# A change to a kernel

A Trainium2 kernel in Tile for eight cores. Each change is traced through the code before it is run; then its result is given, and at the end why.

## The inputs

From the reference program:

~~~python
D_MODEL = 1024
BATCH = 1
SEQ = 512
DEPTH = 2
CHUNK = 64
EPS = 1e-6
HEAD_DIM = 64
H_A = D_MODEL // (2 * HEAD_DIM)
A_PREV_CHUNKS = 8
MAX_REL_DIST = 256
H_B = D_MODEL // (2 * HEAD_DIM)
H_B_KV = H_B // 4
B_WINDOW = 128
B_PREV_CHUNKS = B_WINDOW // CHUNK
ATTN_PROJ = 3 * H_A * HEAD_DIM + H_B * HEAD_DIM + 2 * H_B_KV * HEAD_DIM
D_INNER = 2 * D_MODEL
SSM_HEAD_DIM = 64
SSM_HEADS = D_INNER // SSM_HEAD_DIM
SSM_GROUPS = 4
SSM_STATE = 128
SSM_CONV = 4
SSD_CHUNK = 64
SSM_CONV_CH = D_INNER + 2 * SSM_GROUPS * SSM_STATE
SSM_PROJ = D_INNER + SSM_CONV_CH + SSM_HEADS
D_FF = ((8 * D_MODEL // 3 + 127) // 128) * 128
FFN_CONV = 3
kernel_name = "chunk_causal_hybrid_attn_ssd_convffn"
_drawn_inputs = setup_float32
def setup_float32(seed: int = 0) -> dict:
    key = jax.random.key(0)
    ks = jax.random.split(key, 24)
    n_even, n_odd = (DEPTH + 1) // 2, DEPTH // 2
    nrm = lambda k, shape, scale: jax.random.normal(k, shape, jnp.float32) * scale
    dt0 = jnp.exp(jax.random.uniform(ks[15], (n_odd, SSM_HEADS), jnp.float32,
                                     np.log(1e-3), np.log(1e-1)))
    return {
        "x": nrm(ks[0], (BATCH, SEQ, D_MODEL), 1.0),
        "norm_mix": 1.0 + nrm(ks[1], (DEPTH, D_MODEL), 0.05),
        "norm_ffn": 1.0 + nrm(ks[2], (DEPTH, D_MODEL), 0.05),
        "attn_w_in": nrm(ks[3], (n_even, D_MODEL, ATTN_PROJ), D_MODEL ** -0.5),
        "attn_w_out": nrm(ks[4], (n_even, (H_A + H_B) * HEAD_DIM, D_MODEL), ((H_A + H_B) * HEAD_DIM) ** -0.5),
        "relpos_table": nrm(ks[5], (n_even, H_A, 2 * MAX_REL_DIST + 1), 0.2),
        "q_norm_a": 1.0 + nrm(ks[6], (n_even, HEAD_DIM), 0.05),
        "k_norm_a": 1.0 + nrm(ks[7], (n_even, HEAD_DIM), 0.05),
        "q_norm_b": 1.0 + nrm(ks[8], (n_even, HEAD_DIM), 0.05),
        "k_norm_b": 1.0 + nrm(ks[9], (n_even, HEAD_DIM), 0.05),
        "sinks": nrm(ks[10], (n_even, H_B), 0.5),
        "ssm_w_in": nrm(ks[11], (n_odd, D_MODEL, SSM_PROJ), D_MODEL ** -0.5),
        "ssm_conv_w": nrm(ks[12], (n_odd, SSM_CONV, SSM_CONV_CH), SSM_CONV ** -0.5),
        "ssm_conv_b": nrm(ks[13], (n_odd, SSM_CONV_CH), 0.02),
        "ssm_dt_bias": dt0 + jnp.log(-jnp.expm1(-dt0)),
        "ssm_a_log": jnp.log(jax.random.uniform(ks[14], (n_odd, SSM_HEADS), jnp.float32, 1.0, 16.0)),
        "ssm_d": 1.0 + nrm(ks[16], (n_odd, SSM_HEADS), 0.1),
        "ssm_norm": 1.0 + nrm(ks[17], (n_odd, D_INNER), 0.05),
        "ssm_w_out": nrm(ks[18], (n_odd, D_INNER, D_MODEL), D_INNER ** -0.5),
        "ffn_w_in": nrm(ks[19], (DEPTH, D_MODEL, 2 * D_FF), D_MODEL ** -0.5),
        "ffn_conv_w": nrm(ks[20], (DEPTH, FFN_CONV, D_FF), FFN_CONV ** -0.5),
        "ffn_conv_b": nrm(ks[21], (DEPTH, D_FF), 0.02),
        "ffn_w_out": nrm(ks[22], (DEPTH, D_FF, D_MODEL), D_FF ** -0.5),
    }
def setup_float32(seed=0):
    import zlib
    import numpy as np
    out = dict(_drawn_inputs(seed))
    spreads = {}
    factors = {'q_norm_a': 8.0,
     'k_norm_a': 8.0,
     'q_norm_b': 5.695,
     'k_norm_b': 4.854,
     'sinks': 3.01,
     'ssm_conv_b': 2.855,
     'ffn_conv_b': 3.706,
     'relpos_table': 3.413}
    for name, (base, spread) in spreads.items():
        noise = np.random.default_rng([zlib.crc32(name.encode()), seed]).standard_normal(out[name].shape)
        drawn = base * np.exp(spread * noise) if base else spread * noise
        out[name] = __import__('jax').numpy.asarray(drawn.astype(out[name].dtype))
    for name, factor in factors.items():
        out[name] = (out[name] * factor).astype(out[name].dtype)
    return out
def setup_inputs():
    return {k: jnp.asarray(v).astype(jnp.bfloat16) for k, v in setup_float32(0).items()}
~~~

## The kernel

This version passes the check below. Parts that the changes do not touch are left out, as marked.

~~~python
import numpy as np
import ml_dtypes
from concourse import mybir
import concourse.bass as bass
AX = ("core_a", "core_b", "hbm")
F32 = mybir.dt.float32
FR_ = mybir.dt.float32r
BF = mybir.dt.bfloat16
AF = mybir.ActivationFunctionType
OP = mybir.AluOpType
NEG = -1.0e30
EPS = 1e-6
G8 = [list(range(8))]
S = 512
NB = 2
T = S // NB
NT = T // 128
def input_shard_spec():
    return {
        "attn_w_out": (None, None, AX),
        "relpos_table": (None, AX, None),
        "sinks": (None, AX),
        "ssm_dt_bias": (None, AX),
        "ssm_a_log": (None, AX),
        "ssm_d": (None, AX),
        "ssm_w_out": (None, None, AX),
        "ffn_w_out": (None, None, AX),
    }
def _consts():
    bf = ml_dtypes.bfloat16
    ident = np.eye(128, dtype=np.float32)
    flip = ident[::-1].copy()
    kl = np.arange(128)[:, None]
    c = np.arange(256)[None, :]
    arel = np.abs(c - kl).astype(np.float32)
    mb = np.zeros((128, 256), np.float32)
    mb[64:, 0:64] = NEG
    mb[:64, 192:256] = NEG
    causal = np.where(np.arange(128)[None, :] >= kl, 0.0, NEG).astype(np.float32)
    blk = np.zeros((128, 128), np.float32)
# ... lines 41 to 58 stand in the diff
    nc = tc.nc
    out = outs[0]
    PE, V, A, GP, SP = nc.tensor, nc.vector, nc.scalar, nc.gpsimd, nc.sync
    pid = SP.partition_id()
    pid4 = pid // 4
    pid2 = pid // 2
    cbn, cfn, sln = _consts()
    cb_d = nc.inline_tensor(cbn, name="cb_d")
    cf_d = nc.inline_tensor(cfn, name="cf_d")
    sl_d = nc.inline_tensor(sln, name="sl_d")
    ext_d = nc.dram_tensor("ext_d", [640], BF)
    A.preload_act_table_set("natural_log_exp_and_others")
    import contextlib
    st = contextlib.ExitStack()
    with st:
        W = st.enter_context(tc.sbuf_pool(name="wts", bufs=1))
        ps = st.enter_context(tc.psum_pool(name="ps", bufs=8))
        wk = st.enter_context(tc.sbuf_pool(name="wk", bufs=2))
        def pt(shape, dt=F32, name="ps"):
            return ps.tile(shape, dt, tag="ps", name=name)
        def mm(o, l, r, start, stop, **kw):
# ... lines 80 to 118 stand in the diff
        SP.dma_start(out=xo[:], in_=ins["x"][0, :, bass.ds(pid * 128, 128)].rearrange("(t p) d -> p t d", p=128))
        wo = W.tile([128, 8, 128], BF, name="wo")
        awo = ins["attn_w_out"]
        SP.dma_start(out=wo[0:64], in_=awo[0, 0:512, :].rearrange("(r p) c -> p r c", p=64))
        SP.dma_start(out=wo[64:128], in_=awo[0, 512:1024, :].rearrange("(r p) c -> p r c", p=64))
# ... lines 124 to 134 stand in the diff
            for j in range(2):
                SP.dma_start(out=wf[l][:, :, j * 352:(j + 1) * 352],
# ... lines 137 to 148 stand in the diff
            SP.dma_start(out=ws[:, :, o:o + n], in_=swi[0, :, bass.ds(off, n)].rearrange("(k p) c -> p k c", p=128))
            o += n
        sb = W.tile([1, 512], BF, name="sb")
        scb = ins["ssm_conv_b"]
# ... lines 153 to 170 stand in the diff
        V.tensor_copy(prm[:], pP[:, 0:66])
        g0 = prm[:, 0:8]
        wq = W.tile([128, 1], F32, name="wq")
        V.tensor_scalar(out=wq[:], in0=prm[:, 64:65], scalar1=0.125, scalar2=None, op0=OP.mult)
        wkk = prm[:, 65:66]
        pP2 = pt([128, 4])
        mm(pP2[:, 0:1], ones[0:1, :], snk[:, 0:1], True, True)
        onesf = W.tile([1, 128], F32, name="onesf")
        V.memset(onesf[:], 1.0)
        mm(pP2[:, 1:2], onesf[:], slp[:], True, True)
        ss = W.tile([128, 2], F32, name="ss")
        V.tensor_copy(ss[:], pP2[:, 0:2])
        sinkc = ss[:, 0:1]
        nslope = W.tile([128, 1], F32, name="nslope")
        V.tensor_scalar(out=nslope[:], in0=ss[:, 1:2], scalar1=-1.0, scalar2=None, op0=OP.mult)
        bB = W.tile([128, 256], BF, name="bB")
        V.scalar_tensor_tensor(out=bB[:], in0=arel, scalar=nslope[:], in1=maskb, op0=OP.mult, op1=OP.add)
# ... lines 188 to 193 stand in the diff
            p = o_.shape[0]
            A.activation(o_, i_, AF.Ln, bias=epsc[0:p], scale=scale)
            A.activation(o_, o_, AF.Exp, scale=-0.5)
        xT = wk.tile([128, 8, S], BF, name="xT", tag="aall")
        x0 = W.tile([128, S], F32, name="x0")
        whi = wk.tile([128, 8, 256], BF, name="whi", tag="gat", bufs=3)
        wlo = wk.tile([128, 8, 256], BF, name="wlo", tag="gat", bufs=3)
# ... lines 201 to 207 stand in the diff
                PE.transpose(pX[:, k, :], xin[:, t, k * 128:(k + 1) * 128], ident)
            if t % 2 == 0:
                A.activation(xT[:, :, t * 128:(t + 1) * 128], pX[:], AF.Copy)
            else:
                V.tensor_copy(xT[:, :, t * 128:(t + 1) * 128], pX[:])
        pX = pt([128, 4, 128], BF)
# ... lines 214 to 220 stand in the diff
        xres = [xres1, x0, xres1]
        def collect(dst, src, pat, b):
            with tc.collective(replica_groups=G8, shared_outs=[dst], sems=1, stream=f"b{b}") as cc:
                (recv,) = cc.sems
                inc = cc.remote_dma_broadcast_einops(dst, src, remote_sem=recv, repeat=pat)
                cc.wait_inc(recv, inc, acquire=[dst])
        def attn_core(b):
            t0 = b * T
            tsl = slice(t0, t0 + T)
            rs, xsq = rstd_of(xT[:, :, tsl], True)
            pqk = pt([128, 2, T])
            for m in range(2):
                for k in range(8):
                    mm(pqk[:, m, :], whi[:, k, m * 128:(m + 1) * 128], xT[:, k, tsl], k == 0, False)
                    mm(pqk[:, m, :], wlo[:, k, m * 128:(m + 1) * 128], xT[:, k, tsl], False, k == 7)
            pv = pt([128, NT + 1, 128])
            for i in range(NT):
                for k in range(8):
                    mm(pv[:, i, :], xT[:, k, t0 + i * 128:t0 + (i + 1) * 128], wa[:, k, 256:384], k == 0, k == 7)
            for i in range(NT):
                for k in range(8):
                    mm(pv[:, NT, i:i + 1], xsq[:, k, i * 128:(i + 1) * 128], ones[:, 0:1], k == 0, k == 7)
            rsc = wk.tile([128, NT], F32, name="rsc")
            rsq(rsc[:], pv[:, NT, 0:NT], 1.0 / 1024)
            V.tensor_tensor(out=vT[:, b * NT:(b + 1) * NT, :], in0=pv[:, 0:NT, :], in1=rsc[:].unsqueeze(2).to_broadcast([128, NT, 128]), op=OP.mult)
            qk = wk.tile([128, 2, T], F32, name="qk", tag="f2", bufs=5)
            V.tensor_tensor(out=qk[:], in0=pqk[:], in1=rs[:].unsqueeze(1).to_broadcast([128, 2, T]), op=OP.mult)
            sqk = wk.tile([128, 2, T], BF, name="sqk")
            A.activation(sqk[:], qk[:], AF.Square)
            pms = pt([128, 2, T])
# ... lines 251 to 257 stand in the diff
            dgA = wk.tile([128, T], BF, name="dgA")
            dgB = wk.tile([128, T], BF, name="dgB")
            for i in range(i0, i1 + 1):
# ... lines 261 to 267 stand in the diff
                mx = wk.tile([128, 1], F32, name="mx", bufs=4)
                V.reduce_max(mx[:], pm[:, :n], axis=mybir.AxisListType.X)
                V.tensor_scalar(out=dgA[:, io:io + 128], in0=ident, scalar1=mx[:], scalar2=-1.0, op0=OP.mult, op1=OP.mult)
# ... lines 271 to 277 stand in the diff
                mx2 = wk.tile([128, 1], F32, name="mx2", bufs=4)
                V.reduce_max(mx2[:], pm2[:, :n], axis=mybir.AxisListType.X)
                V.tensor_scalar(out=mx2[:], in0=mx2[:], scalar1=sinkc, scalar2=None, op0=OP.max)
                V.tensor_scalar(out=dgB[:, io:io + 128], in0=ident, scalar1=mx2[:], scalar2=-1.0, op0=OP.mult, op1=OP.mult)
            pA = wk.tile([128, 4, T], BF, name="pA")
            pB = wk.tile([128, NT + 1, T], BF, name="pB")
            def scores(j, ilo, ihi, H, bias, bl, dg, dst):
                n = (ihi - ilo + 1) * 128
# ... lines 286 to 321 stand in the diff
        def residual(b, psum, prev, nxt):
            tsl = slice(b * T, (b + 1) * T)
            xb = wk.tile([128, T], BF, name="xb")
            V.tensor_tensor(out=xb[:], in0=psum, in1=prev[:, tsl], op=OP.add)
            V.tensor_tensor(out=nxt[:, tsl], in0=psum, in1=prev[:, tsl], op=OP.add)
            xall = wk.tile([128, 8, T], BF, name="xall", tag="gat", bufs=3)
            collect(xall[:], xb[:], "R p f -> S p R f", b)
            return xall
        def attn_out(b, oall):
            p = pt([128, T])
            for r in range(8):
                mm(p[:], wo[:, r, :], oall[:, r, :], r == 0, r == 7)
            return residual(b, p[:], x0, xres[0])
        def rstd_of(xall, both=False):
            xsq = wk.tile([128, 8, T], BF, name="xsq")
            V.tensor_tensor(out=xsq[:, 0:4, :], in0=xall[:, 0:4, :], in1=xall[:, 0:4, :], op=OP.mult)
            A.activation(xsq[:, 4:8, :], xall[:, 4:8, :], AF.Square)
            p = pt([128, T])
            for k in range(8):
                mm(p[:], ones, xsq[:, k, :], k == 0, k == 7)
            rs = wk.tile([128, T], F32, name="rs")
            rsq(rs[:], p[:], 1.0 / 1024)
            return (rs, xsq) if both else rs
# ... lines 345 to 362 stand in the diff
        def ffn_in(l, b, xall):
            t0 = b * T
            rs = rstd_of(xall)
            banks = [pt([118, 2, T]) for _ in range(3)]
            order = [("g", 0), ("g", 1), ("g", 2), ("u", 2), ("u", 0), ("u", 1)]
            for idx, (kind, m) in enumerate(order):
                dst = banks[idx // 2][:, idx % 2, :]
                base = m if kind == "g" else 352 + m
                for k in range(8):
                    mm(dst, wf[l][:, k, base:base + 352:3], xall[:, k, :], k == 0, k == 7)
            rb = rs[0:118].unsqueeze(1)
            V.tensor_tensor(out=gbuf[l][:, 0:2, 2 + t0:2 + t0 + T], in0=banks[0][:], in1=rb.to_broadcast([118, 2, T]), op=OP.mult)
            V.tensor_tensor(out=gbuf[l][:, 2:3, 2 + t0:2 + t0 + T], in0=banks[1][:, 0:1, :], in1=rb, op=OP.mult)
            up = wk.tile([118, 3, T], BF, name="up")
            V.tensor_tensor(out=up[:, 2:3, :], in0=banks[1][:, 1:2, :], in1=rb, op=OP.mult)
            V.tensor_tensor(out=up[:, 0:2, :], in0=banks[2][:], in1=rb.to_broadcast([118, 2, T]), op=OP.mult)
            pc = [pt([118, 2, T]), pt([118, 1, T])]
            act = wk.tile([118, 3, T], BF, name="act")
            for m in range(3):
# ... lines 382 to 402 stand in the diff
                for m in range(3):
                    mm(p[:], w2[0][0:118, r, m, :], aall[:, r, m, :], r + m == 0, r == 7 and m == 2)
            return residual(b, p[:], prev, nxt)
# ... lines 406 to 422 stand in the diff
            for t in range(2):
                mm(pD[:, t:t + 1], sel2[:, t, :], hp[:, 2:3], True, True)
            dc = W.tile([128, 2], F32, name="dc")
            V.tensor_copy(dc[:], pD[:])
            for t in range(2):
                V.tensor_scalar(out=dgD[:, t, :], in0=ident, scalar1=dc[:, t:t + 1], scalar2=None, op0=OP.mult)
            V.tensor_tensor(out=wso[:], in0=wso[:], in1=prm[:, 32:48].unsqueeze(2).to_broadcast([128, 16, 128]), op=OP.mult)
        def silu(dst, src):
# ... lines 431 to 477 stand in the diff
            eb = [pt([128, 2, T]) for _ in range(2)]
            for h in range(4):
                mm(eb[h // 2][:, h % 2, :], self_[:, h, :], eacs[:], True, True)
            cv = [pt([128, 2, T]) for _ in range(2)]
            xa = wk.tile([128, 4, T], BF, name="xa")
            for m in range(4):
# ... lines 484 to 490 stand in the diff
            for idx in range(2):
                for k in range(8):
                    mm(bz[:, idx, :], ws[:, k, idx * 128:(idx + 1) * 128], xall[:, k, :], k == 0, k == 7)
            z = wk.tile([128, 2, T], F32, name="z", tag="f2", bufs=5)
            V.tensor_tensor(out=z[:], in0=bz[:], in1=rb2, op=OP.mult)
            sz = wk.tile([128, 2, T], F32, name="sz", tag="f2", bufs=5)
            silu(sz[:], z[:])
            ce = wk.tile([128, 4, T], BF, name="ce")
            ebl = wk.tile([128, 4, NT], F32, name="ebl")
            for h in range(2):
                V.tensor_tensor(out=ce[:, 2 * h:2 * h + 2, :], in0=eb[h][:], in1=xa[:, 3:4, :].to_broadcast([128, 2, T]), op=OP.mult)
                V.tensor_copy(ebl[:, 2 * h:2 * h + 2, :], eb[h][:, :, 127::128])
            py = pt([128, 2, T])
            for c in range(NT):
                cc = b * NT + c
                cs = slice(c * 128, (c + 1) * 128)
                pT = pt([128, 3, 128], BF)
                for q, m in enumerate((0, 1, 2)):
                    PE.transpose(pT[:, q, :], xa[:, m, cs], ident)
                bt = wk.tile([128, 128], BF, name="bt")
                A.activation(bt[:], pT[:, 2, :], AF.Copy)
                xd = wk.tile([128, 4, 64], BF, name="xd")
                V.tensor_tensor(out=xd[:], in0=pT[:, 0:2, :].rearrange("p a (h q) -> p (a h) q", h=2), in1=col[:, c, 1, :].unsqueeze(2).to_broadcast([128, 4, 64]), op=OP.mult)
                pcb = pt([128, 128])
                mm(pcb[:], xa[:, 2, cs], xa[:, 3, cs], True, True)
                pdec = pt([128, 4, 128])
                for h in range(4):
                    mm(pdec[:, h, :], self_[:, h, :], acs[:, cs], True, False)
                    mm(pdec[:, h, :], ident, causal, False, True)
                dec = wk.tile([128, 4, 128], BF, name="dec")
                for h in range(4):
                    A.activation(dec[:, h, :], pdec[:, h, :], AF.Exp, bias=col[:, c, 0, h:h + 1])
                Gm = wk.tile([128, 4, 128], BF, name="Gm")
                V.tensor_tensor(out=Gm[:], in0=dec[:], in1=pcb[:].unsqueeze(1).to_broadcast([128, 4, 128]), op=OP.mult)
                if cc > 0:
                    sbf = wk.tile([128, 4, 64], BF, name="sbf")
                    A.activation(sbf[:], state[:], AF.Copy)
                for h in range(4):
                    dst = py[(h % 2) * 64:(h % 2) * 64 + 64, h // 2, cs]
                    mm(dst, xd[:, h, :], Gm[:, h, :], True, False, skip_group_check=True)
                    if cc > 0:
                        mm(dst, sbf[:, h, :], ce[:, h, cs], False, False, skip_group_check=True)
                    mm(dst, dgD[:, h // 2, (h % 2) * 64:(h % 2) * 64 + 64], xa[:, h // 2, cs], False, True, skip_group_check=True)
                if cc < 3:
                    xw = wk.tile([128, 4, 64], BF, name="xw")
                    V.tensor_tensor(out=xw[:], in0=xd[:], in1=col[:, c, 2, :].unsqueeze(2).to_broadcast([128, 4, 64]), op=OP.mult)
                    pst = pt([128, 256])
                    mm(pst[:], bt[:], xw[:].rearrange("p a b -> p (a b)"), True, True)
                    pstv = pst[:].rearrange("p (a b) -> p a b", a=4)
                    if cc == 0:
                        V.tensor_copy(state[:], pstv)
                    else:
                        V.tensor_tensor(out=state[:], in0=state[:], in1=ebl[:, :, c:c + 1].to_broadcast([128, 4, 64]), op=OP.mult)
                        V.tensor_tensor(out=state[:], in0=state[:], in1=pstv, op=OP.add)
            yb = wk.tile([128, 2, T], BF, name="yb", tag="sqk")
            V.tensor_tensor(out=yb[:], in0=py[:], in1=sz[:], op=OP.mult)
# ... lines 547 to 553 stand in the diff
            yv = yall[:].rearrange("p r (m t) -> p (r m) t", m=2)
            ysq0 = wk.tile([128, 8, T], BF, name="ysq0", tag="xsq")
            ysq1 = wk.tile([128, 8, T], BF, name="ysq1", tag="xsq")
            V.tensor_tensor(out=ysq0[:], in0=yv[:, 0:8, :], in1=yv[:, 0:8, :], op=OP.mult)
            A.activation(ysq1[:], yv[:, 8:16, :], AF.Square)
            pn = [pt([128, 2, T]) for _ in range(2)]
            pg = [pt([128, 2, T]) for _ in range(2)]
            for g in range(4):
                for q in range(4):
                    mm(pg[g // 2][:, g % 2, :], wso[:, 4 * g + q, :], yv[:, 4 * g + q, :], q == 0, q == 3)
            rg = wk.tile([128, 4, T], F32, name="rg", bufs=1)
            for g in range(4):
                for q in range(4):
                    mm(pn[g // 2][:, g % 2, :], ones, (ysq0 if g < 2 else ysq1)[:, (4 * g + q) % 8, :], q == 0, q == 3)
            for h in range(2):
                rsq(rg[:, 2 * h:2 * h + 2, :], pn[h][:], 1.0 / 512)
                V.tensor_tensor(out=rg[:, 2 * h:2 * h + 2, :], in0=rg[:, 2 * h:2 * h + 2, :], in1=pg[h][:], op=OP.mult)
            V.tensor_tensor(out=rg[:, 0:2, :], in0=rg[:, 0:2, :], in1=rg[:, 2:4, :], op=OP.add)
            V.tensor_tensor(out=rg[:, 0, :], in0=rg[:, 0, :], in1=rg[:, 1, :], op=OP.add)
            return residual(b, rg[:, 0, :], xres[1], xres[2])
        def final(b, aall):
            t0 = b * T
            fo = wk.tile([128, NT, 128], BF, name="fo")
            p = pt([128, NT, 128])
            for i in range(NT):
                q = slice(i * 128, (i + 1) * 128)
                for r in range(8):
                    for m in range(3):
                        mm(p[:, i, :], aall[:, r, m, q], w2[1][0:118, r, m, :], r + m == 0, False)
                mm(p[:, i, :], xres[2][:, t0 + i * 128:t0 + (i + 1) * 128], identf, False, True)
            V.tensor_copy(fo[:], p[:])
            fall = wk.tile([128, 8, NT * 128], BF, name="fall", tag="gat", bufs=3)
            collect(fall[:], fo[:].rearrange("p a b -> p (a b)"), "R p f -> S p R f", b)
            for i in range(NT):
                SP.dma_start(out=out[0, t0 + i * 128:t0 + (i + 1) * 128, :].rearrange("p (r f) -> p r f", r=8),
# ... lines 589 to 602 left out
~~~

## The check

Each version is built for the chip and then run in the instruction-level simulator with its race detector on. The run must end, and the outputs must be finite and agree with the reference within bounds. A version can fail by a data race, a semaphore race, a deadlock, NaN or inf, wrong values, a read of memory that it has not written, or a refusal by the build. The simulator fills memory that was never written with NaN and refuses most reads of bytes that still belong to an earlier tile. Tile gives a tile its slot at its first write; tiles of one tag take their slots in the order in which the code first writes them, while other ready work may be reordered; a deadlock over slots is found when the kernel is built. The race detector takes semaphore waits and drains, with what follows from them, as order. Queue order serves between TensorE's matmuls and transposes, except in the row-tile case below; on another engine it does not order a compute instruction's write after an earlier compute instruction's read, whatever the distance. It also counts as data races, when nothing orders them, two engines on one PSUM bank and 32-partition quadrant, reads included; two matmuls from different row tiles of one tiling mode into one bank and quadrant; and two Pool instructions in which different Q7 cores both read or both write the same 16 partitions, the cores being counted from each operand's start partition. A wait on an engine's compute instruction covers its earlier compute instructions. Most reads of SBUF or PSUM bytes last written under another tensor's name are refused, padding included.

## Change 1, to the kernel above

~~~diff
--- before.py
+++ after.py
@@ -41,18 +41,17 @@
     blk[:64, :64] = 1.0 / 64
     blk[64:, 64:] = 1.0 / 64
     ones = np.ones((128, 128), np.float32)
-    cb = np.concatenate([ident, flip, arel, mb, causal, blk, ones], axis=1).astype(bf)
-    sel = np.zeros((4, 4, 128), np.float32)
+    cb = np.concatenate([ident, flip, arel, mb, causal, blk, ones, ones / 128], axis=1).astype(bf)
+    sel = np.zeros((128, 4, 128), np.float32)
+    scol = np.zeros((128, 4), np.float32)
     for h in range(4):
-        sel[h, h] = 1.0
-    sel2 = np.zeros((4, 2, 128), np.float32)
+        sel[32 * h, h] = 1.0
+        scol[32 * h, h] = 1.0
+    sel2 = np.zeros((128, 2, 128), np.float32)
     for t in range(2):
-        sel2[2 * t, t, :64] = 1.0
-        sel2[2 * t + 1, t, 64:] = 1.0
-    cf = np.zeros((128, 128 + 768), np.float32)
-    cf[:, :128] = ident
-    cf[:4, 128:640] = sel.reshape(4, 512)
-    cf[:4, 640:896] = sel2.reshape(4, 256)
+        sel2[64 * t, t, :64] = 1.0
+        sel2[64 * t + 32, t, 64:] = 1.0
+    cf = np.concatenate([ident, sel.reshape(128, 512), sel2.reshape(128, 256), scol], axis=1).astype(np.float32)
     slopes = (2.0 ** (-np.arange(1, 9, dtype=np.float32))).reshape(8, 1).astype(np.float32)
     return cb, cf, slopes
 def kernel(tc, ins, outs):
@@ -80,39 +79,39 @@
             return PE.matmul(o, l, r, start=start, stop=stop, **kw)
         xin = wk.tile([128, 4, 1024], BF, name="xin", tag="aall")
         xsrc = ins["x"][0].rearrange("(t p) d -> p t d", p=128)
-        cb = W.tile([128, 1152], BF, name="cb")
+        cb = W.tile([128, 1280], BF, name="cb")
         PR = W.tile([128, 128], BF, name="PR")
         wa = W.tile([128, 8, 384], BF, name="wa")
         awi = ins["attn_w_in"]
+        A.dma_start(out=cb[:], in_=cb_d[:, :])
+        GP.dma_start(out=PR[0:16, :], in_=ins["norm_mix"].rearrange("l (k p) -> (l k) p", p=128))
+        for r, nm, c0 in ((64, "q_norm_a", 0), (64, "q_norm_b", 64), (65, "k_norm_a", 0), (65, "k_norm_b", 64)):
+            A.dma_start(out=PR[r:r + 1, c0:c0 + 64], in_=ins[nm][0:1, :])
+        GP.dma_start(out=PR[16:32, :], in_=ins["norm_ffn"].rearrange("l (k p) -> (l k) p", p=128))
+        GP.dma_start(out=PR[32:48, :], in_=ins["ssm_norm"].rearrange("l (k p) -> (l k) p", p=128))
         SP.dma_start(out=xin[:, 0, :], in_=xsrc[:, 0, :])
-        SP.dma_start(out=PR[0:16, :], in_=ins["norm_mix"].rearrange("l (k p) -> (l k) p", p=128))
-        SP.dma_start(out=cb[:], in_=cb_d[:, :])
+        cw = ins["ssm_conv_w"]
         for j, off in enumerate([pid * 64, 1536 + pid * 64, 512 + pid * 64, 2048 + pid4 * 64, 1024 + pid * 64, 2176 + pid4 * 64]):
             SP.dma_start(out=wa[:, :, j * 64:(j + 1) * 64],
                          in_=awi[0, :, bass.ds(off, 64)].rearrange("(k p) c -> p k c", p=128))
             if j in (0, 2, 4):
                 SP.dma_start(out=xin[:, j // 2 + 1, :], in_=xsrc[:, j // 2 + 1, :])
-        for r, nm, c0 in ((64, "q_norm_a", 0), (64, "q_norm_b", 64), (65, "k_norm_a", 0), (65, "k_norm_b", 64)):
-            SP.dma_start(out=PR[r:r + 1, c0:c0 + 64], in_=ins[nm][0:1, :])
-        SP.dma_start(out=PR[16:32, :], in_=ins["norm_ffn"].rearrange("l (k p) -> (l k) p", p=128))
-        SP.dma_start(out=PR[32:48, :], in_=ins["ssm_norm"].rearrange("l (k p) -> (l k) p", p=128))
-        cw = ins["ssm_conv_w"]
         for tap in range(4):
             SP.dma_start(out=PR[48 + 2 * tap:50 + 2 * tap, :], in_=cw[0, tap, bass.ds(pid * 256, 256)].rearrange("(j p) -> j p", p=128))
         SP.dma_start(out=PR[56:60, :], in_=cw[0, :, bass.ds(2048 + pid2 * 128, 128)])
         SP.dma_start(out=PR[60:64, :], in_=cw[0, :, bass.ds(2560 + pid2 * 128, 128)])
         tab = ins["relpos_table"]
         ext = W.tile([1, 640], BF, name="ext")
-        SP.dma_start(out=ext[:, 0:385], in_=tab[0, 0:1, 128:513])
+        GP.dma_start(out=ext[:, 0:385], in_=tab[0, 0:1, 128:513])
         V.tensor_copy(ext[:, 385:640], ext[:, 384:385].to_broadcast([1, 255]))
-        SP.dma_start(out=ext_d[:].unsqueeze(0), in_=ext[:])
+        GP.dma_start(out=ext_d[:].unsqueeze(0), in_=ext[:])
         bk = W.tile([128, 512], BF, name="bk")
         toe = bass.AP(ext_d[:].tensor, 1, [[1, 128], [1, 512]])
-        SP.dma_start(out=bk[:], in_=toe)
-        cf = W.tile([128, 896], F32, name="cf")
-        SP.dma_start(out=cf[:], in_=cf_d[:, :])
+        GP.dma_start(out=bk[:], in_=toe)
+        cf = W.tile([128, 900], F32, name="cf")
+        GP.dma_start(out=cf[:], in_=cf_d[:, :])
         snk = W.tile([1, 2], BF, name="snk")
-        SP.dma_start(out=snk[:, 0:1], in_=ins["sinks"][0:1, 0:1])
+        GP.dma_start(out=snk[:, 0:1], in_=ins["sinks"][0:1, 0:1])
         slp = W.tile([1, 1], F32, name="slp")
         SP.dma_start(out=slp[:], in_=sl_d[bass.ds(pid, 1), :])
         xo = W.tile([128, 4, 128], BF, name="xo")
@@ -124,11 +123,9 @@
         wf = [W.tile([128, 8, 736], BF, name=f"wf{l}") for l in range(2)]
         w2 = [W.tile([128, 8, 3, 128], BF, name=f"w2{l}") for l in range(2)]
         FR = W.tile([8, 354], BF, name="FR")
-        fb = [W.tile([1, 354], BF, name=f"fb{l}") for l in range(2)]
         fin_, fcw, fcb, fwo = ins["ffn_w_in"], ins["ffn_conv_w"], ins["ffn_conv_b"], ins["ffn_w_out"]
         V.memset(FR[:], 0.0)
         for l in range(2):
-            V.memset(fb[l][:], 0.0)
             GP.memset(wf[l][:, :, 704:736], 0.0)
             GP.memset(w2[l][96:128], 0.0)
         def load_ffn(l):
@@ -137,12 +134,13 @@
                              in_=fin_[l, :, bass.ds(pid * 352 + j * 2816, 352)].rearrange("(k p) c -> p k c", p=128))
             if l == 0:
                 SP.dma_start(out=FR[0:6, 0:352], in_=fcw[:, :, bass.ds(pid * 352, 352)].rearrange("l t c -> (l t) c"))
-            SP.dma_start(out=fb[l][:, 0:352], in_=fcb[l:l + 1, bass.ds(pid * 352, 352)])
+                SP.dma_start(out=FR[6:8, 0:352], in_=fcb[:, bass.ds(pid * 352, 352)])
             src = fwo[l].rearrange("(r q) c -> r q c", r=8)
             SP.dma_start(out=w2[l][:117], in_=src[:, 0:351, :].rearrange("r (p m) c -> p r m c", m=3))
             SP.dma_start(out=w2[l][117:118, :, 0, :], in_=src[:, 351:352, :].rearrange("r p c -> p r c"))
         load_ffn(0)
         ws = W.tile([128, 8, 772], BF, name="ws")
+        wdt = W.tile([128, 8, 128], BF, name="wdt")
         swi = ins["ssm_w_in"]
         o = 0
         for off, n in ((pid * 256, 256), (2048 + pid * 256, 256), (4096 + pid2 * 128, 128), (4608 + pid2 * 128, 128), (5120 + pid * 4, 4)):
@@ -153,18 +151,19 @@
         SP.dma_start(out=sb[:, 0:256], in_=scb[0:1, bass.ds(pid * 256, 256)])
         SP.dma_start(out=sb[:, 256:384], in_=scb[0:1, bass.ds(2048 + pid2 * 128, 128)])
         SP.dma_start(out=sb[:, 384:512], in_=scb[0:1, bass.ds(2560 + pid2 * 128, 128)])
-        h4 = W.tile([4, 4], BF, name="h4")
+        hr = W.tile([1, 3, 4], BF, name="hr")
         for j, nm in enumerate(("ssm_dt_bias", "ssm_a_log", "ssm_d")):
-            SP.dma_start(out=h4[:, j:j + 1], in_=ins[nm].rearrange("o h -> h o"))
+            GP.dma_start(out=hr[:, j, :], in_=ins[nm][0:1, :])
         wso = W.tile([128, 16, 128], BF, name="wso")
         SP.dma_start(out=wso[:], in_=ins["ssm_w_out"][0].rearrange("(k p) c -> p k c", p=128))
         load_ffn(1)
         ident, flip = cb[:, 0:128], cb[:, 128:256]
         arel, maskb, causal = cb[:, 256:512], cb[:, 512:768], cb[:, 768:896]
-        blk, ones = cb[:, 896:1024], cb[:, 1024:1152]
+        blk, ones, ones128 = cb[:, 896:1024], cb[:, 1024:1152], cb[:, 1152:1280]
         identf = cf[:, 0:128]
-        self_ = cf[0:4, 128:640].rearrange("p (h m) -> p h m", h=4)
-        sel2 = cf[0:4, 640:896].rearrange("p (h m) -> p h m", h=2)
+        self_ = cf[:, 128:640].rearrange("p (h m) -> p h m", h=4)
+        sel2 = cf[:, 640:896].rearrange("p (h m) -> p h m", h=2)
+        scol = cf[:, 896:900]
         pP = pt([128, 128], BF)
         PE.transpose(pP[:, 0:66], PR[0:66, :], ident[0:66, 0:66])
         prm = W.tile([128, 66], F32, name="prm")
@@ -188,6 +187,8 @@
         V.memset(bk[0:64, 0:64], NEG)
         epsc = W.tile([128, 1], F32, name="epsc")
         V.memset(epsc[:], EPS)
+        c40 = W.tile([128, 1], F32, name="c40")
+        V.memset(c40[:], 40.0)
         onec = W.tile([128, 1], F32, name="onec")
         V.memset(onec[:], 1.0)
         def rsq(o_, i_, scale):
@@ -201,7 +202,7 @@
         for k in range(8):
             V.tensor_scalar(out=whi[:, k, :], in0=wa[:, k, 0:256], scalar1=prm[:, k:k + 1], scalar2=None, op0=OP.mult)
             V.scalar_tensor_tensor(out=wlo[:, k, :], in0=wa[:, k, 0:256], scalar=prm[:, k:k + 1], in1=whi[:, k, :], op0=OP.mult, op1=OP.subtract)
-            GP.tensor_scalar(out=wa[:, k, 256:384], in0=wa[:, k, 256:384], scalar1=prm[:, k:k + 1], scalar2=None, op0=OP.mult)
+            V.tensor_scalar(out=wa[:, k, 256:384], in0=wa[:, k, 256:384], scalar1=prm[:, k:k + 1], scalar2=None, op0=OP.mult)
         for t in range(4):
             pX = pt([128, 8, 128], BF)
             for k in range(8):
@@ -214,7 +215,11 @@
         for t in range(4):
             PE.transpose(pX[:, t, :], xo[:, t, :], ident)
         A.activation(x0[:], pX[:].rearrange("p a b -> p (a b)"), AF.Copy)
-        qn = W.tile([128, S], FR_, name="qn")
+        qn = W.tile([128, 2, S], FR_, name="qn")
+        zc = W.tile([128, 1], F32, name="zc")
+        V.memset(zc[:], 0.0)
+        V.tensor_copy(qn[64:128, 0, :], zc[64:128].to_broadcast([64, S]))
+        V.tensor_copy(qn[0:64, 1, :], zc[0:64].to_broadcast([64, S]))
         kn = W.tile([128, S], FR_, name="kn")
         vT = W.tile([128, 4, 128], BF, name="vT")
         xres1 = W.tile([128, S], F32, name="xres1")
@@ -251,7 +256,8 @@
             mm(pms[:].rearrange("p a b -> p (a b)"), blk, sqk[:].rearrange("p a b -> p (a b)"), True, True)
             rqk = wk.tile([128, 2, T], F32, name="rqk", tag="f2", bufs=5)
             rsq(rqk[:], pms[:], 1.0)
-            V.scalar_tensor_tensor(out=qn[:, tsl], in0=qk[:, 0, :], scalar=wq[:], in1=rqk[:, 0, :], op0=OP.mult, op1=OP.mult)
+            for h, P in enumerate((slice(0, 64), slice(64, 128))):
+                V.scalar_tensor_tensor(out=qn[P, h, tsl], in0=qk[P, 0, :], scalar=wq[P], in1=rqk[P, 0, :], op0=OP.mult, op1=OP.mult)
             V.scalar_tensor_tensor(out=kn[:, tsl], in0=qk[:, 1, :], scalar=wkk, in1=rqk[:, 1, :], op0=OP.mult, op1=OP.mult)
             i0, i1 = b * NT, (b + 1) * NT - 1
             HA, HB = slice(0, 64), slice(64, 128)
@@ -261,7 +267,7 @@
                 io = (i - i0) * 128
                 n = (i + 1) * 128
                 pm = pt([128, 512])
-                mm(pm[:, :n], qn[HA, i * 128:(i + 1) * 128], kn[HA, 0:n], True, False)
+                mm(pm[:, :n], qn[:, 0, i * 128:(i + 1) * 128], kn[:, 0:n], True, False)
                 for j in range(i + 1):
                     D = i - j
                     mm(pm[:, j * 128:(j + 1) * 128], bk[:, D * 128:(D + 1) * 128], flip, False, j == i)
@@ -271,7 +277,7 @@
                 j0 = max(i - 1, 0)
                 n = (i - j0 + 1) * 128
                 pm2 = pt([128, 256])
-                mm(pm2[:, :n], qn[HB, i * 128:(i + 1) * 128], kn[HB, j0 * 128:(i + 1) * 128], True, False)
+                mm(pm2[:, :n], qn[:, 1, i * 128:(i + 1) * 128], kn[:, j0 * 128:(i + 1) * 128], True, False)
                 for j in range(j0, i + 1):
                     D = i - j
                     mm(pm2[:, (j - j0) * 128:(j - j0 + 1) * 128], bB[:, D * 128:(D + 1) * 128], ident, False, j == i)
@@ -286,36 +292,38 @@
                 q0 = (ilo - i0) * 128
                 pS = pt([128, T])
                 D = ilo - j
-                mm(pS[:, :n], kn[H, j * 128:(j + 1) * 128], qn[H, ilo * 128:(ihi + 1) * 128], True, False)
+                mm(pS[:, :n], kn[:, j * 128:(j + 1) * 128], qn[:, H, ilo * 128:(ihi + 1) * 128], True, False)
                 mm(pS[:, :n], bl, bias[:, D * 128:D * 128 + n], False, False)
                 mm(pS[:, :n], ones, dg[:, q0:q0 + n], False, True)
                 A.activation(dst[:, q0:q0 + n], pS[:, :n], AF.Exp)
             for j in range(i1 + 1):
-                scores(j, max(j, i0), i1, HA, bk, flip, dgA, pA[:, j, :])
+                scores(j, max(j, i0), i1, 0, bk, flip, dgA, pA[:, j, :])
             for j in range(max(i0 - 1, 0), i1 + 1):
-                scores(j, max(j, i0), min(j + 1, i1), HB, bB, ident, dgB, pB[:, j - i0 + 1, :])
-            pes = pt([1, T])
-            mm(pes[:], ones[:, 0:1], dgB[:], True, True)
-            es = wk.tile([1, T], BF, name="es")
-            A.activation(es[:], pes[:], AF.Exp, bias=sinkc[0:1])
-            po = pt([128, T])
-            pd = pt([128, T])
+                scores(j, max(j, i0), min(j + 1, i1), 1, bB, ident, dgB, pB[:, j - i0 + 1, :])
+            pes = pt([128, T])
+            mm(pes[:], ones, dgB[:], True, True)
+            es = wk.tile([128, T], BF, name="es")
+            A.activation(es[:], pes[:], AF.Exp, bias=sinkc)
+            po = pt([128, 2, T])
+            pd = pt([128, 2, T])
             for i in range(i0, i1 + 1):
                 q = slice((i - i0) * 128, (i - i0 + 1) * 128)
+                j0 = max(i - 1, 0)
                 for j in range(i + 1):
-                    mm(po[HA, q], vT[:, j, 0:64], pA[:, j, q], j == 0, j == i)
+                    mm(po[:, 0, q], vT[:, j, :], pA[:, j, q], j == 0, j == i)
+                for j in range(j0, i + 1):
+                    mm(po[:, 1, q], vT[:, j, :], pB[:, j - i0 + 1, q], j == j0, j == i)
                 for j in range(i + 1):
-                    mm(pd[HA, q], ones[:, 0:64], pA[:, j, q], j == 0, j == i)
-                j0 = max(i - 1, 0)
+                    mm(pd[:, 0, q], ones, pA[:, j, q], j == 0, j == i)
                 for j in range(j0, i + 1):
-                    mm(po[HB, q], vT[:, j, 64:128], pB[:, j - i0 + 1, q], j == j0, j == i)
-                for j in range(j0, i + 1):
-                    mm(pd[HB, q], ones[:, 0:64], pB[:, j - i0 + 1, q], j == j0, False)
-                mm(pd[HB, q], ones[0:1, 0:64], es[:, q], False, True)
-            rec = wk.tile([128, T], F32, name="rec")
-            V.reciprocal(rec[:], pd[:])
+                    mm(pd[:, 1, q], ones, pB[:, j - i0 + 1, q], j == j0, False)
+                mm(pd[:, 1, q], ones128, es[:, q], False, True)
+            rec = wk.tile([128, 2, T], F32, name="rec", tag="f2", bufs=5)
+            A.activation(rec[:], pd[:], AF.Ln)
+            A.activation(rec[:], rec[:], AF.Exp, scale=-1.0)
             ob = wk.tile([128, T], BF, name="ob")
-            V.tensor_tensor(out=ob[:], in0=po[:], in1=rec[:], op=OP.mult)
+            V.tensor_tensor(out=ob[HA], in0=po[HA, 0, :], in1=rec[HA, 0, :], op=OP.mult)
+            V.tensor_tensor(out=ob[HB], in0=po[HB, 1, :], in1=rec[HB, 1, :], op=OP.mult)
             oall = wk.tile([128, 8, T], BF, name="oall", tag="gat", bufs=3)
             collect(oall[:], ob[:], "R p f -> S p R f", b)
             return oall
@@ -345,18 +353,25 @@
         def fold(w, n, gcol):
             for k in range(8):
                 V.tensor_scalar(out=w[:, k, 0:n], in0=w[:, k, 0:n], scalar1=prm[:, gcol + k:gcol + k + 1], scalar2=None, op0=OP.mult)
-        fw = W.tile([118, 3, 6], F32, name="fw")
-        dgF = [W.tile([118, 3, 3, 118], BF, name=f"dgF{l}") for l in range(2)]
+        fw = W.tile([118, 3, 8], F32, name="fw")
+        dgF = [W.tile([118, 3, 4, 118], BF, name=f"dgF{l}") for l in range(2)]
+        def sigmoid(dst, src):
+            p = src.shape[0]
+            A.activation(dst, src, AF.Relu, bias=c40[0:p])
+            A.activation(dst, dst, AF.Exp, scale=-1.0, bias=c40[0:p])
+            A.activation(dst, dst, AF.Ln, bias=onec[0:p])
+            A.activation(dst, dst, AF.Exp, scale=-1.0)
         def prep_ffn(l):
             if l == 0:
-                pf = pt([118, 3, 6], BF)
+                pf = pt([118, 3, 8], BF)
                 for m in range(3):
-                    PE.transpose(pf[:, m, :], FR[0:6, m:m + 352:3], ident[0:6, 0:6])
+                    PE.transpose(pf[:, m, :], FR[0:8, m:m + 352:3], ident[0:8, 0:8])
                 V.tensor_copy(fw[:], pf[:])
             fold(wf[l], 704, 16 + 8 * l)
             for m in range(3):
-                for tap in range(3):
-                    GP.tensor_scalar(out=dgF[l][:, m, tap, :], in0=ident[0:118, 0:118], scalar1=fw[:, m, 3 * l + tap:3 * l + tap + 1], scalar2=None, op0=OP.mult)
+                for tap in range(4):
+                    c = 3 * l + tap if tap < 3 else 6 + l
+                    V.tensor_scalar(out=dgF[l][:, m, tap, :], in0=ident[0:118, 0:118], scalar1=fw[:, m, c:c + 1], scalar2=None, op0=OP.mult)
         gb_ = W.tile([118, 3, S + 2], BF, name="gbuf")
         gbuf = [gb_, gb_]
         GP.memset(gb_[:, :, 0:2], 0.0)
@@ -382,21 +397,19 @@
                 d = pc[m // 2][:, m % 2, :]
                 for tap in range(3):
                     mm(d, dgF[l][:, m, tap, :], gbuf[l][:, m, t0 + tap:t0 + tap + T], tap == 0, False)
-                mm(d, fb[l][:, m:m + 352:3], onesrow[:], False, True)
+                mm(d, dgF[l][:, m, 3, :], onesT[0:118, :], False, True)
             for h, (m0, m1) in enumerate(((0, 2), (2, 3))):
                 n = m1 - m0
                 e = wk.tile([118, 2, T], F32, name="e", tag="f2", bufs=5)
-                A.activation(e[:, 0:n], pc[h][:], AF.Exp, scale=-1.0)
-                V.tensor_scalar(out=e[:, 0:n], in0=e[:, 0:n], scalar1=1.0, scalar2=None, op0=OP.add)
-                V.reciprocal(e[:, 0:n], e[:, 0:n])
+                sigmoid(e[:, 0:n], pc[h][:])
                 tt = wk.tile([118, 2, T], F32, name="tt", tag="f2", bufs=5)
                 V.tensor_tensor(out=tt[:, 0:n], in0=pc[h][:], in1=up[:, m0:m1], op=OP.mult)
                 V.tensor_tensor(out=act[:, m0:m1], in0=tt[:, 0:n], in1=e[:, 0:n], op=OP.mult)
             aall = wk.tile([118, 8, 3 * T], BF, name="aall")
             collect(aall[:], act[:].rearrange("p m t -> p (m t)"), "R p f -> S p R f", b)
             return aall[:].rearrange("p r (m t) -> p r m t", m=3)
-        onesrow = W.tile([1, T], BF, name="onesrow")
-        V.memset(onesrow[:], 1.0)
+        onesT = W.tile([128, T], BF, name="onesT")
+        V.memset(onesT[:], 1.0)
         def ffn_out(b, aall, prev, nxt):
             p = pt([128, T])
             for r in range(8):
@@ -406,17 +419,29 @@
         xbuf = W.tile([128, 4, S + 3], BF, name="xbuf")
         GP.memset(xbuf[:, :, 0:3], 0.0)
         state = W.tile([128, 4, 64], F32, name="state")
-        dgS = W.tile([128, 4, 4, 128], BF, name="dgS")
+        dgS = W.tile([128, 4, 5, 128], BF, name="dgS")
         dgD = W.tile([128, 2, 128], BF, name="dgD")
-        hp = W.tile([4, 4], F32, name="hp")
+        hp = W.tile([128, 4], F32, name="hp")
         gateS = {}
         def prep_ssm():
             fold(ws, 772, 8)
             for m in range(4):
                 for tap in range(4):
                     col = (48 + 2 * tap + m) if m < 2 else (56 + tap if m == 2 else 60 + tap)
-                    GP.tensor_scalar(out=dgS[:, m, tap, :], in0=ident, scalar1=prm[:, col:col + 1], scalar2=None, op0=OP.mult)
-            V.tensor_copy(hp[:, 0:3], h4[:, 0:3])
+                    V.tensor_scalar(out=dgS[:, m, tap, :], in0=ident, scalar1=prm[:, col:col + 1], scalar2=None, op0=OP.mult)
+            V.tensor_copy(wdt[:].rearrange("p k (h r) -> p k h r", h=4), ws[:, :, 768:772].unsqueeze(3).to_broadcast([128, 8, 4, 32]))
+            hrx = wk.tile([1, 3, 128], BF, name="hrx", bufs=1)
+            V.tensor_copy(hrx[:].rearrange("p j (h r) -> p j h r", h=4), hr[:].unsqueeze(3).to_broadcast([1, 3, 4, 32]))
+            ph = pt([128, 8])
+            for j in range(3):
+                mm(ph[:, j:j + 1], hrx[:, j, :], ones[0:1, 0:1], True, True)
+            for m in range(4):
+                mm(ph[:, 4 + m:5 + m], sb[:, m * 128:(m + 1) * 128], ones[0:1, 0:1], True, True)
+            V.tensor_copy(hp[:, 0:3], ph[:, 0:3])
+            sbc = W.tile([128, 4], F32, name="sbc")
+            V.tensor_copy(sbc[:], ph[:, 4:8])
+            for m in range(4):
+                V.tensor_scalar(out=dgS[:, m, 4, :], in0=ident, scalar1=sbc[:, m:m + 1], scalar2=None, op0=OP.mult)
             A.activation(hp[:, 1:2], hp[:, 1:2], AF.Exp)
             V.tensor_scalar(out=hp[:, 1:2], in0=hp[:, 1:2], scalar1=-1.0, scalar2=None, op0=OP.mult)
             pD = pt([128, 2])
@@ -431,47 +456,45 @@
             e = wk.tile([128, 2 * T], F32, name="es1", tag="f2", bufs=5)
             n = src.shape[1] * src.shape[2]
             ev = e[:, 0:n].rearrange("p (a b) -> p a b", a=src.shape[1])
-            A.activation(ev, src, AF.Exp, scale=-1.0)
-            V.tensor_scalar(out=ev, in0=ev, scalar1=1.0, scalar2=None, op0=OP.add)
-            V.reciprocal(ev, ev)
+            sigmoid(ev, src)
             V.tensor_tensor(out=dst, in0=src, in1=ev, op=OP.mult)
         def ssm_core(b, xall):
             t0 = b * T
             rs = rstd_of(xall)
             rb2 = rs[:].unsqueeze(1).to_broadcast([128, 2, T])
-            pdt = pt([4, T])
+            pdt = pt([128, T])
             for k in range(8):
-                mm(pdt[:], ws[:, k, 768:772], xall[:, k, :], k == 0, k == 7)
+                mm(pdt[:], wdt[:, k, :], xall[:, k, :], k == 0, k == 7)
             bx = [pt([128, 2, T]) for _ in range(2)]
             for idx in range(4):
                 for k in range(8):
                     mm(bx[idx // 2][:, idx % 2, :], ws[:, k, 256 + idx * 128:384 + idx * 128], xall[:, k, :], k == 0, k == 7)
             for h in range(2):
                 V.tensor_tensor(out=xbuf[:, 2 * h:2 * h + 2, 3 + t0:3 + t0 + T], in0=bx[h][:], in1=rb2, op=OP.mult)
-            u = wk.tile([4, T], F32, name="u", bufs=1)
-            V.tensor_tensor(out=u[:], in0=pdt[:], in1=rs[0:4], op=OP.mult)
+            u = wk.tile([128, T], F32, name="u", bufs=1)
+            V.tensor_tensor(out=u[:], in0=pdt[:], in1=rs[:], op=OP.mult)
             V.tensor_scalar(out=u[:], in0=u[:], scalar1=hp[:, 0:1], scalar2=None, op0=OP.add)
-            au = wk.tile([4, T], F32, name="au", bufs=1)
+            au = wk.tile([128, T], F32, name="au", bufs=1)
             A.activation(au[:], u[:], AF.Abs)
             A.activation(au[:], au[:], AF.Exp, scale=-1.0)
-            A.activation(au[:], au[:], AF.Ln, bias=onec[0:4])
-            dt = wk.tile([4, T], F32, name="dt", bufs=1)
+            A.activation(au[:], au[:], AF.Ln, bias=onec[:])
+            dt = wk.tile([128, T], F32, name="dt", bufs=1)
             V.scalar_tensor_tensor(out=dt[:], in0=u[:], scalar=0.0, in1=au[:], op0=OP.max, op1=OP.add)
-            dA = wk.tile([4, T], F32, name="dA", bufs=1)
+            dA = wk.tile([128, T], F32, name="dA", bufs=1)
             V.tensor_scalar(out=dA[:], in0=dt[:], scalar1=hp[:, 1:2], scalar2=None, op0=OP.mult)
-            acs = wk.tile([4, T], F32, name="acs", bufs=1)
-            wx = wk.tile([4, T], F32, name="wx", bufs=1)
+            acs = wk.tile([128, T], F32, name="acs", bufs=1)
+            wx = wk.tile([128, T], F32, name="wx", bufs=1)
             for c in range(NT):
                 cs = slice(c * 128, (c + 1) * 128)
                 V.tensor_tensor_scan(out=acs[:, cs], data0=ones4[:], data1=dA[:, cs], initial=0.0, op0=OP.mult, op1=OP.add)
                 A.activation(wx[:, cs], acs[:, cs], AF.Exp, scale=-1.0, bias=acs[:, c * 128 + 127:c * 128 + 128])
-            eacs = wk.tile([4, T], F32, name="eacs", bufs=1)
+            eacs = wk.tile([128, T], F32, name="eacs", bufs=1)
             A.activation(eacs[:], acs[:], AF.Exp)
             pcol = pt([128, NT, 3, 4])
             for c in range(NT):
                 cs = slice(c * 128, (c + 1) * 128)
                 for q, src in enumerate((acs, dt, wx)):
-                    mm(pcol[:, c, q, :], src[:, cs], identf[0:4, 0:4], True, True)
+                    mm(pcol[:, c, q, :], src[:, cs], scol, True, True)
             col = wk.tile([128, NT, 3, 4], F32, name="col")
             V.tensor_copy(col[:, :, 1:3, :], pcol[:, :, 1:3, :])
             V.tensor_scalar(out=col[:, :, 0, :], in0=pcol[:, :, 0, :], scalar1=-1.0, scalar2=None, op0=OP.mult)
@@ -484,7 +507,7 @@
                 d = cv[m // 2][:, m % 2, :]
                 for tap in range(4):
                     mm(d, dgS[:, m, tap, :], xbuf[:, m, t0 + tap:t0 + tap + T], tap == 0, False)
-                mm(d, sb[:, m * 128:(m + 1) * 128], onesrow[:], False, True)
+                mm(d, dgS[:, m, 4, :], onesT[:], False, True)
             for h in range(2):
                 silu(xa[:, 2 * h:2 * h + 2, :], cv[h][:])
             bz = pt([128, 2, T])
@@ -547,7 +570,7 @@
             yall = wk.tile([128, 8, 2 * T], BF, name="yall", tag="aall")
             collect(yall[:], yb[:].rearrange("p a b -> p (a b)"), "R p f -> S p R f", b)
             return yall
-        ones4 = W.tile([4, 128], F32, name="ones4")
+        ones4 = W.tile([128, 128], F32, name="ones4")
         V.memset(ones4[:], 1.0)
         def ssm_out(b, yall):
             tsl = slice(b * T, (b + 1) * T)
~~~

### Trace

1. The diff, in its order.
 - Constants: `cb` gains `ones / 128` (1280 columns). `cf` becomes 900 columns, with `sel`, `sel2` and `scol` on 128 rows and head h at row 32h.
 - Loads: `cb` and the q/k norm rows go to the ACT queue. Norm rows, `ext`, `ext_d`, `bk`, `cf`, `snk` and the head parameters go to GP.
 - FFN: `fb` is removed, its rows go to `FR[6:8]`, and `dgF` has a fourth diagonal.
 - SSM: `wdt`, `hr`, `hrx`, `ph` and `sbc` are new. `hp`, `u`, `au`, `dt`, `dA`, `acs`, `wx`, `eacs` and `ones4` take 128 partitions, and `dgS` has a fifth diagonal.
 - Attention: `qn` is `[128, 2, S]` with zero halves. `pes`, `es`, `po`, `pd` and `rec` are widened, and `rec` joins tag `f2`.
 - Activations: `sigmoid` uses Relu, Exp, Ln and Exp. Several GP `tensor_scalar` instructions move to V.

2. `cf`: 128 + 512 + 256 + 4 = 900, matching `W.tile([128, 900], F32`. `cb`: 128+128+256+256+128+128+128+128 = 1280, so `ones128` at 1152:1280 is in bounds and holds 1/128, exact in bf16. Closed.

3. `PR` is read as `PR[0:66, :]`. Rows 0–15, 16–31 and 32–47 come from GP, 48–55, 56–59 and 60–63 from SP, and 64–65 in two halves from ACT. All 66 rows are written. Do the different queues leave them unordered? Tile tracks tile accesses and sets the semaphores. The chain `ext` → `ext_d` → `toe` now runs on GP. The Trainium skill says one queue does not order dependent DMAs and a completion wait is needed; Tile tracks these accesses too. `toe` ends at 1+127+511 = 639, inside 640. The loads neither cast nor transpose, so GP may issue them.

4. `FR` is zeroed whole, then rows 0–5 and 6–7 are loaded under the same name. For m = 2, `FR[0:8, 2:354:3]` covers columns 2 to 353, which is 118. `pf` is `[118, 3, 8]`, so each bf16 transpose has an even count and starts at m*16 bytes. The index for l = 0 is 0, 1, 2, 6; for l = 1 it is 3, 4, 5, 7. These match the `(l t)` rows and `fcb` row l. The bias product `dgF[...3] x onesT[0:118]` adds the bias for each output row. Closed by `c = 3 * l + tap if tap < 3 else 6 + l`.

5. `qn`: do the zero halves reach every column? `qn[64:128, 0, :]` and `qn[0:64, 1, :]` get `zc` over all 512, and the other halves are written per `tsl`. In `mm(pm[:, :n], qn[:, 0, ...], kn[:, 0:n]...)`, rows 64–127 multiply finite `kn` values by zero, so head A alone remains. For b = 0, i = 0, n is 128; for b = 1, i = 3, n is 512, all of `kn` written by then. The same holds in `scores` with H = 0 or 1. All are full-row matmuls, so no second row tile writes the bank.

6. `po` is 2*256*4 = 2048 bytes, one bank. The group `po[:, 0, q]` ends at j == i before `po[:, 1, q]` starts. A start clears bits and leaves finished data. `pd` does likewise: its second group runs from j0 and ends with `ones128` against `es`. All 128 rows of `es` equal exp(sink − max), and their sum over 128 rows times 1/128 is that value. For i = 0 and i = 3 the pB indices are 1 and 1, 2, all written by `scores`. The unused halves of `po` are finite. `pd` contains about one term near 1, so Ln is safe, and Exp with scale −1 gives the reciprocal. `ob[HA]` and `ob[HB]` take the right halves, with one PSUM input each.

7. `sigmoid`: relu(x + 40), then exp(40 − that) = exp(−x) for x ≥ −40, and exp(40) = 2.4e17 below. Ln(1 + e) is then at most 40, and exp(−ln(1+e)) is the sigmoid. The Trainium skill (activation LUTs) says relu is in every table set and the preloaded set has exp and ln. The addition to 40 rounds at about 4e-6. Closed.

8. SSM heads: `wdt` repeats each of columns 768:772 32 times, after `fold(ws, 772, 8)`. `hrx` repeats the parameters likewise, and `ph` columns 0–2 and 4–7 are single K = 1 products. Each later start clears only bits. `hp[:, 3]` is unread. Thus row 32h + r holds head h everywhere. `scol` picks row 32h into column h, `self_` spreads row 32h to all outputs, and `sel2` picks rows 64t and 64t + 32, heads 2t and 2t+1. The other rows are finite, so the zeros are harmless. `ones4` is 128 rows, matching the scan. `sbc` returns the bf16 bias into `dgS[:, m, 4, :]` exactly.

9. PSUM slots: every new `pt` fits 2 KiB and `ph` is consumed before `pD`. `rec` in `f2` comes after `qk` and `rqk`, so at most three of five slots are held per attention half. No cycle is seen.

10. SBUF space: does the total still fit? Growth: cb 256, wdt 2048, cf 16, hr less h4 16, qn 2048, fw 24, dgF 1416, dgS 1024, hrx 768, sbc 16, c40 and zc 8, less fb 1416 and the old rec tag 2048. Net +4176 bytes. The tiles are all printed apart from the last lines, so a sum is possible.

11. Pool `W`, bytes per partition:
 - cb 2560, PR 256, wa 6144, ext 1280, bk 1024, cf 3600, snk and slp 8, xo 1024, wo 2048: 17944.
 - wf 23552, w2 12288, FR 708, ws 12352, wdt 2048, sb 1024, hr 24, wso 4096: running 74036.
 - prm 264, wq 4, onesf 512, ss and nslope 12, bB 512, epsc/c40/onec 12, x0 2048, qn 4096, zc 4, kn 2048, vT 1024, xres1 2048: 86620.
 - fw 96, dgF 5664, gbuf 3084, onesT 512, xbuf 4120, state 1024, dgS 5120, dgD 512, hp/sbc/dc 40, ones4 512: 107304.

12. Pool `wk`, slots included:
 - aall 2*12288 = 24576, gat 3*4096 = 12288, xsq 8192, f2 5*2048 = 10240, rsc 16, sqk 2048, dgA and dgB 2048, mx and mx2 32: 59440.
 - pA 4096, pB 3072, es 1024, ob 1024, xb 1024, rs 2048, up 3072, act 3072, hrx 768: 78640.
 - seven `bufs=1` rows 7168, col 192, xa 4096, ce 4096, ebl 64, bt 512, xd 1024, dec 2048, Gm 2048, sbf 1024, xw 1024, rg 4096, fo 1024: 107056.

13. Together 214360 bytes. The Trainium skill (SBUF) gives 224 KiB active less 16 KiB of DMA scratch, about 208 KiB = 212992. The sum is over by 1368 bytes, while before the change it was 210184, under by 2808. Could one-partition tiles share space? Their bytes are reserved on all partitions. Could pools be freed early? Both are entered in `st` and live to the end. Padding could only add. The limit is given as approximate, so a slightly larger usable size would let it through.

14. Weighing: the arithmetic, indices and orders of steps 2 to 9 close. The one fault found is the space total, which the build meets before any instruction runs and on every schedule. The forecast is a refusal by the build for lack of SBUF, with the remaining doubt lying in the exact usable size.

Verdict before the run: the build refuses it (chance of passing: 42 in 100).

### Result

The version was refused by the build.

~~~text
ValueError: Not enough space for pool "wk" with 104.8125 kb per partition, max_allocated=0 in MemoryType.SB. There was 102.625 kb per partition left
Pool allocated at kernel.py:84
~~~

## Trying a fix

Step 13 already found this fault. The message gives `wk` 104.8125 KiB, 107328 bytes against step 12's 107056, with 102.625 KiB left after `W`. The shortage is 2240 bytes. Sharing slots between `u` and `wx`, `au` and `eacs`, and `hrx` and `u` frees 2816.

~~~diff
--- before.py
+++ after.py
@@ -431,5 +431,5 @@
                     V.tensor_scalar(out=dgS[:, m, tap, :], in0=ident, scalar1=prm[:, col:col + 1], scalar2=None, op0=OP.mult)
             V.tensor_copy(wdt[:].rearrange("p k (h r) -> p k h r", h=4), ws[:, :, 768:772].unsqueeze(3).to_broadcast([128, 8, 4, 32]))
-            hrx = wk.tile([1, 3, 128], BF, name="hrx", bufs=1)
+            hrx = wk.tile([1, 3, 128], BF, name="hrx", tag="u", bufs=1)
             V.tensor_copy(hrx[:].rearrange("p j (h r) -> p j h r", h=4), hr[:].unsqueeze(3).to_broadcast([1, 3, 4, 32]))
             ph = pt([128, 8])
@@ -484,10 +484,10 @@
             V.tensor_scalar(out=dA[:], in0=dt[:], scalar1=hp[:, 1:2], scalar2=None, op0=OP.mult)
             acs = wk.tile([128, T], F32, name="acs", bufs=1)
-            wx = wk.tile([128, T], F32, name="wx", bufs=1)
+            wx = wk.tile([128, T], F32, name="wx", tag="u", bufs=1)
             for c in range(NT):
                 cs = slice(c * 128, (c + 1) * 128)
                 V.tensor_tensor_scan(out=acs[:, cs], data0=ones4[:], data1=dA[:, cs], initial=0.0, op0=OP.mult, op1=OP.add)
                 A.activation(wx[:, cs], acs[:, cs], AF.Exp, scale=-1.0, bias=acs[:, c * 128 + 127:c * 128 + 128])
-            eacs = wk.tile([128, T], F32, name="eacs", bufs=1)
+            eacs = wk.tile([128, T], F32, name="eacs", tag="au", bufs=1)
             A.activation(eacs[:], acs[:], AF.Exp)
             pcol = pt([128, NT, 3, 4])
~~~

`wk` falls to 102.0625 KiB, 576 bytes under the space left. `u` and `au` are last read by the write of `dt`, before `wx` and `eacs` are first written, and `hrx` ends at the `ph` products. The next batch's `u` and `au` wait only for matmuls that need nothing from it, so no slot cycle arises. Every byte read is rewritten under its own name. The remaining risk is a numerical or build fault that the refusal hid. Chance of passing: 85 in 100.

The patched version passed the check.

The run confirms that the shared slots fit and give no deadlock, race or wrong value; it was not run on a chip. The patch cures the fault by lowering the need. With it the next batch's `u` now waits for the `pcol` products reading `wx`, and its `au` for the `eb` products reading `eacs`. No hunk was tested alone. By the same sums, giving `ob` the tag `xb` would save another 1024 bytes.

## Why change 1 failed

The deciding rule is that all pools open at once must fit the usable SBUF of a partition, with each buffer rounded up to 32 bytes. The Trainium skill's SBUF page puts that at about 208 KiB, and the space left after `W` agrees. Before the change only spare space protected the kernel: 2808 bytes in raw sums, less than the change adds.

On a chip. The build refuses this version, so no program exists and nothing reaches a chip.

The trace in hindsight. The forecast was right. Steps 10 to 13 decided it: the growth of 4176 bytes and the raw pool sums of 107304 and 107056 all recount.

Step 13's "over by 1368 bytes" is right for the raw sums against 212992 but understates the real shortage of 2240. Step 12's raw total lacks 272 bytes of rounding: 48 for `rsc` and 112 each for `mx` and `mx2`. Step 13 mentioned rounding only as "Padding could only add". Rounding `W` the same way gives 107744, which with the 105088 left in the message makes 212832, within 160 bytes of 212992.

Step 10 allowed for unprinted last lines. The result settles the doubt over the approximate limit. Steps 2 to 9 were not run on this version; the patched version, which keeps those lines but for the tags of `hrx`, `wx` and `eacs`, passed.

To carry over. When a change widens long-lived tiles and adds diagonals in a nearly full SBUF, sum both pools with slot counts and round each buffer to 32 bytes. A one-partition tile costs its full row bytes on every partition.
